# A change to a kernel

A Trainium2 kernel in raw Bass. Each change is traced through the code before it is run; then its result is given, and at the end why.

## The inputs

From the reference program:

~~~python
D_MODEL = 1024
BATCH = 1
SEQ = 512
DEPTH = 1
N_HEADS = 16
HEAD_DIM = 64
N_KV_GROUPS = 4
HEADS_PER_GROUP = N_HEADS // N_KV_GROUPS
CMP_BLOCK = 32
CMP_STRIDE = 16
CMP_HIDDEN = 256
SEL_BLOCK = 64
N_SELECT = 16
WINDOW = 512
NSA_Q_BLOCK = 64
FORCE = 1e4
CONV_DIM = D_MODEL
CONV_WIDTH = 3
N_MEM = 256
MEM_HEADS = 4
MEM_HEAD_DIM = D_MODEL // MEM_HEADS
REL_BUCKETS = 32
REL_MAX_DIST = 128
D_FF = 2816
EPS = 1e-6
NEG = -1e30
NSA_WIDTH = N_HEADS * HEAD_DIM
KV_WIDTH = N_KV_GROUPS * HEAD_DIM
MEM_WIDTH = MEM_HEADS * MEM_HEAD_DIM
IN_SPLITS = (NSA_WIDTH, 6 * KV_WIDTH, 3 * N_HEADS, 3 * CONV_DIM, MEM_WIDTH, 3 * D_MODEL)
IN_WIDTH = NSA_WIDTH + 6 * KV_WIDTH + 3 * N_HEADS + 3 * CONV_DIM + MEM_WIDTH + 3 * D_MODEL
CHUNK = 64
SWA_HEADS = 16
SWA_KV_HEADS = 2
SWA_HEAD_DIM = 64
SWA_GROUP = SWA_HEADS // SWA_KV_HEADS
SWA_WINDOW = 128
SWA_WIN_CHUNKS = SWA_WINDOW // CHUNK
SWA_BLOCK = 128
GLA_HEADS = 4
GLA_KEY_DIM = D_MODEL // 2
GLA_VAL_DIM = D_MODEL
def setup_inputs(seed=0):
    out = dict(first_inputs(seed))
    for name, value in second_inputs(seed + 1).items():
        if name != "x":
            out[name + "_2"] = value
    return out
def setup_inputs(seed=0):
    import zlib
    import numpy as np
    out = dict(_drawn_inputs(seed))
    spreads = {}
    factors = {'q_norm_g': 8.0,
     'k_norm_g': 8.0,
     'cmp_pe_k': 8.0,
     'cmp_pe_v': 4.072,
     'conv_b': 5.011,
     'mem_norm_g': 8.0,
     'mem_q_norm_g': 8.0,
     'mem_k_norm_g': 8.0,
     'ffn2_norm_g': 2.673,
     'norm_mix_w_2': 4.821,
     'b_gate_2': 8.0,
     'attn_sinks_2': 8.0,
     'gla_gate_b_2': 4.805,
     'gla_norm_w_2': 8.0,
     'norm_mem_q_w_2': 8.0,
     'norm_mem_kv_w_2': 8.0,
     'norm_ffn_w_2': 15.332,
     'norm_final_w_2': 8.06}
    for name, (base, spread) in spreads.items():
        noise = np.random.default_rng([zlib.crc32(name.encode()), seed]).standard_normal(out[name].shape)
        drawn = base * np.exp(spread * noise) if base else spread * noise
        out[name] = __import__('jax').numpy.asarray(drawn.astype(out[name].dtype))
    for name, factor in factors.items():
        out[name] = (out[name] * factor).astype(out[name].dtype)
    return out
~~~

## The kernel

This version passes the check below. Parts that the changes do not touch are left out, as marked.

~~~python
from contextlib import ExitStack
from itertools import chain
import numpy as np
import concourse.bass as bass
from concourse import mybir
F32 = mybir.dt.float32
F32R = mybir.dt.float32r
ALU = mybir.AluOpType
ACT = mybir.ActivationFunctionType
AX = mybir.AxisListType
P = 128
S = 512
D = 1024
FF = 2816
HF = FF // 2
KD = D // P
# ... lines 17 to 19 left out
ARENA = 28928
C_ID, C_INV, C_SEL, C_C1024, C_C256, C_ANY, C_END = 0, 128, 256, 258, 259, 260, 261
# ... lines 22 to 55 left out
for _name, _k in (("g1", 8), ("gmix", 8), ("g2", 8), ("gmem", 8), ("cw", 24), ("cb", 8), ("gq", 1), ("gk", 1),
                  ("gmq", 2), ("gmk", 2), ("gmix2", 8), ("bg2", 16), ("ggla", 2), ("gmemq2", 8),
                  ("gmemkv2", 8), ("gf2", 8), ("gfin", 8), ("pek", 16), ("pev", 16), ("sink", 16)):
    VECS[_name] = (_n, _k)
# ... lines 60 to 68 stand in the diff
        self.handle, self.value, self.reached = handle, 0, {}
    def tick(self, *items, by=1):
        self.value += by
        for item in items:
            self.reached[item] = self.value
        return self.handle, by
    def at(self, item):
        return self.handle, self.reached.get(item, 0)
class Once:
    def __init__(self, eng):
        self.eng, self.met = eng, {}
    def wait_ge(self, handle, value):
        if value > self.met.get(handle.name, 0):
            self.met[handle.name] = value
            self.eng.wait_ge(handle, value)
class Count:
    def then_inc(self, handle, by):
        return self
    def wait_ge(self, handle, value):
        return self
# ... lines 89 to 92 left out
class Banks:
# ... lines 94 to 98 left out
    def use(self, role, item, hold=False):
# ... lines 100 to 105 left out
        before, self.owner[b] = self.owner[b], item
        self.of[item] = self.aps[b]
        if hold:
            self.held.add(b)
        return self.aps[b], before
    def let_go(self, item):
        self.held.discard(self.owner.index(item))
# ... lines 113 to 118 stand in the diff
        self.kind, self.number, self.tiles = kind, number, tiles
        self.pt = number % 2
        self.more = more
class Job:
    def __init__(self, steps, after=()):
        self.steps, self.after, self.ready, self.done = steps, after, 0.0, False
WIDE = dict(wide=24, memv=12, cmp=7, sv=13, mk2=13, mv2=13)
SMALL = dict(widestat=2, widefin=2, sqstat=4, sqfin=4, skstat=4, skfin=4, cscore=16, cturn=2, hturn=1, kc1=2, vc=1, gn=2,
             gdec=8, gvt=2, gkt=2, gcum=5, gnorm=2, gspread=2, nstat=2, nspread=2, mk2s=1)
class Work:
    def __init__(self):
        self.items, self.units, self.heads, self.tiles = [], [], [], []
# ... lines 131 to 138 stand in the diff
        return len(self.units) - 1
# ... lines 140 to 146 stand in the diff
            job.ready = self.spent + (wanted or 0)
            return
        job.done = True
    def able(self, jobs):
# ... lines 151 to 164 left out
    def catch_up(self, n=None):
        now, self.later[:n] = self.later[:n], []
        for item in now:
            item()
    def first_merge(self, m):
        new = m not in self.merged
        self.merged.add(m)
        return new
def order():
# ... lines 174 to 188 stand in the diff
                if f == 0 and (m in (4, 7, 10) if h == 0 else m in (1, 4, 7)):
                    w.add("table_out", tables.pop(0))
                if h:
                    w.step(jobs)
            for m in range(KD):
                a = w.unit(wo, h * KD + m, 6 * P)
                b = w.unit(wo, h * KD + m, 5 * P, 6 * P)
                w.add_units("ffo", (f, h, m), [a, b])
# ... lines 197 to 203 stand in the diff
        for k in range(8):
            w.add("memnorm", i, k)
            if k % 2:
                yield
        w.add("memstat", i)
        yield
    def conv(groups):
# ... lines 211 to 230 left out
    def attend(heads, jobs, total=0, lag=5, vlag=3):
# ... lines 232 to 335 left out
    def memory_branch():
# ... lines 337 to 357 left out
        heads = []
        for h in range(4):
# ... lines 360 to 370 left out
            def after(h=h):
# ... lines 372 to 382 left out
    def one(*item):
        return lambda: w.add(*item)
    def both(f, g):
        def call():
            f()
            g()
        return call
    def sparse_branch(left):
# ... lines 391 to 396 left out
        heads, own = [], {}
        for g in range(4):
# ... lines 399 to 410 left out
            for r in range(4):
                for a in range(2):
                    p, q = r // 2, 2 * (r % 2) + a
                    at, more = {}, {}
# ... lines 415 to 422 left out
                    if q == 3:
                        def before(p=p, g=g):
                            w.lin("sgate", 2 * g + p, name="w_merge", j=2 * g + p)
                        def after(p=p, g=g, n=len(w.heads) + len(heads)):
# ... lines 427 to 429 left out
                        more = dict(before=before, after=after)
# ... lines 431 to 435 left out
    def project_out(name, pj, nxt, jobs):
        w.add("banks", OPEN)
        for k in range(KD):
# ... lines 439 to 445 stand in the diff
    def gla():
        w.lin("alr", name="w_alr", j=0)
        yield
# ... lines 449 to 492 left out
    def second_mixer():
# ... lines 494 to 512 left out
        heads = []
        for g in range(4):
# ... lines 515 to 518 left out
            for r in range(4):
                more = dict(at={0: prepare}) if r == 0 else {}
# ... lines 521 to 542 left out
    def mem2_keys():
        for q in range(2):
            w.lin("mk2", q, name="w_mk2", j=q)
        w.add("mk2s")
# ... lines 547 to 578 stand in the diff
    project_out("w_out", 0, 2, [])
    ffn(1, 2, "f2_in", "f2_in", "f2_out", 0, 2 * KF, 3, [])
    w.add("spill", 1)
    second_mixer()
# ... lines 583 to 594 left out
def build(nc, A, out):
    stack = ExitStack()
    w = order()
    unit = w.units
    def sb(name, shape, dt=F32):
        return stack.enter_context(nc.sbuf_tensor("t_" + name, shape, dt))[:]
    vec = sb("vec", [P, NVEC])
    relx = sb("relx", [33, 16])
    negs = sb("negs", [P, 16])
    bg2 = sb("bg2", [P, 16])
# ... lines 605 to 607 left out
    def place(name, at, cols, dt=F32):
        assert at + cols <= ARENA + NRAW * UNIT
        return nc.alloc_sbuf_tensor_at("t_" + name, [P, cols], dt, offset=base + 4 * at)[:]
    def f32(ap):
        return ap.bitcast(F32)
    raw = [place(f"raw{i}", ARENA + i * UNIT, UNIT) for i in range(NRAW)]
    wlo = [place(f"wlo{i}", ARENA + i * UNIT, UNIT, F32R) for i in range(NRAW)]
    whi = [sb(f"whi{i}", [P, UNIT], F32R) for i in range(NHI)]
    XT = sb("XT", [P, KD, S])
    XH = sb("XH", [P, KD, S], F32R)
    XL = sb("XL", [P, KD, S], F32R)
    RB = sb("RB", [P, S])
    cst = sb("cst", [P, C_END])
    T = [sb(f"tmp{i}", [P, S]) for i in range(5)]
    FX = place("FX", 0, 5632)
# ... lines 623 to 627 left out
    MK = [place(f"MK{q}", 5120 + 2048 * q, 2048, F32R).rearrange("p (k n) -> p k n", k=8) for q in range(2)]
    MV = [place(f"MV{q}", 9216 + 2048 * q, 2048, F32R).rearrange("p (k n) -> p k n", k=2) for q in range(2)]
    MQ = [[place(f"MQ{d}{q}", 13312 + 1024 * (2 * d + q), 1024, F32R).rearrange("p (k n) -> p k n", k=2) for q in range(2)]
          for d in range(2)]
    PM = place("PM", 17408, 4096, F32R)
    ZER = place("ZER", 21504, 256)
# ... lines 634 to 643 left out
    VS = place("VS", 5120, 5120, F32R).rearrange("p (a c j n) -> p a c j n", a=2, c=2, j=4)
# ... lines 645 to 676 left out
    VM = VM_.rearrange("p (c j n) -> p c j n", c=2, j=2)
    ZER2 = place("ZER2", 6400, 256)
    QM = place("QM", 6656, 2048, F32R).rearrange("p (h n) -> p h n", h=4)
    P2 = place("P2", 8704, 4096, F32R)
    OM = [place(f"OM{q}", 12800 + q * 1024, 1024, F32R).rearrange("p (k n) -> p k n", k=2) for q in range(2)]
# ... lines 682 to 685 left out
    gqn = sb("gqn", [P, 6])
# ... lines 687 to 690 left out
    banks = Banks([stack.enter_context(nc.psum_tensor(f"bank{i}", [P, 512], F32))[:] for i in range(8)])
# ... lines 692 to 695 left out
    def v(name, j=0, n=1):
        return vec[:, VECS[name][0] + j:VECS[name][0] + j + n]
# ... lines 698 to 701 left out
    OH, G = FX[0:33, 4096:4736], FX[0:16, 4736:5376]
# ... lines 703 to 711 left out
        return (pp2 if hd.kind in ("win", "mm2") else pp)[t % RING]
# ... lines 713 to 730 left out
    def sink(hd):
        return negs[:, 4 * hd.more["g"] + hd.more["r"]:4 * hd.more["g"] + hd.more["r"] + 1] if hd.kind == "win" else None
    def signal(name):
        return Signal(stack.enter_context(nc.semaphore("s_" + name)))
    full = signal("bank_full")
    w_hi, w_lo = signal("weight_hi"), signal("weight_lo")
    x_hi, x_lo = signal("operand_hi"), signal("operand_lo")
    evac, copied = signal("bank_evacuated"), signal("bank_copied")
# ... lines 739 to 744 stand in the diff
    d_b = [signal(f"d_b{i}") for i in range(KD)]
    d_o = [signal(f"d_o{i}") for i in range(KD)]
    d_c, d_vec, d_rel, d_oh, d_w2, d_g = (signal("d_" + n) for n in ("c", "vec", "rel", "oh", "w2", "g"))
    d_tb = [signal(f"d_tb{r}") for r in range(4)]
# ... lines 749 to 760 left out
    def norm_r(ni):
        return rn[:, 8 * ni:8 * ni + 4], rn[:, 8 * ni + 4:8 * ni + 8]
    NT = {("n", i): 4 for i in range(7)}
    def pe_program(e):
        on = Once(e)
        banks.begin()
        def mm(o, l, r, start, stop):
            return e.matmul(o, l, r, start=start, stop=stop, skip_group_check=True)
        def three(o, lh, ll, rh, rl, start, stop):
            mm(o, lh, rh, start, False)
            mm(o, lh, rl, False, False)
            return mm(o, ll, rh, False, stop)
        def take(role, item, hold=False):
            b, before = banks.use(role, item, hold)
            if before is not None:
                on.wait_ge(*freed(before))
            return b
        def weights(n):
# ... lines 779 to 784 stand in the diff
        def dense(item, n, xh, xl, ready, role="d", cols=S, nk=KD, k0=0, first=True, last=True):
            b = take(role, item) if first else banks[item]
            hi, lo = weights(n)
            for k in range(nk):
# ... lines 789 to 796 left out
        def natural(items, n, q, nq, xh, xl, ready, cols, per, role="d"):
            bs = [take(role, item, nq > 1) if q == 0 else banks[item] for item in items]
            hi, lo = weights(n)
            for i, b in enumerate(bs):
# ... lines 801 to 805 left out
                done = [items[i]] if q == nq - 1 else []
# ... lines 807 to 809 left out
        def set_banks(rings):
            banks.rings = rings
        def spread(item, r, nt, h0, h1, role="s"):
            b = take(role, item)
            n = h1 - h0
            wd = P // n
            for i in range(nt):
                for h in range(n):
                    f = mm(b[wd * h:wd * h + wd, i * P:(i + 1) * P],
                           r[:, i, h0 + h:h0 + h + 1].to_broadcast([P, wd]), ident, True, True)
            f.then_inc(*full.tick(item))
        def stat(item, parts, nt, g, sel, role="s"):
            b = take(role, item)
            n = len(parts) * g
            o = b[:, 0:nt * n].rearrange("p (i h) -> p i h", i=nt)
            for q, ap in enumerate(parts):
                for i in range(nt):
                    f = mm(o[:, i, q * g:(q + 1) * g], ap[:, i * P:(i + 1) * P], sel, True, True)
            f.then_inc(*full.tick(item))
# ... lines 829 to 846 stand in the diff
        def conv(m, part, n):
            dense(("conv", m, part), n, *X, ("n", 1))
        def convg(m, n):
            dense(("convg", m), n, *X, ("n", 1))
# ... lines 851 to 855 left out
        def widestat(what, h):
            b = take("s", ("widestat", what, h))
            on.wait_ge(*curve.at(("wsq", what, h, 1)))
# ... lines 859 to 870 left out
        def score(t):
# ... lines 872 to 890 left out
            elif hd.kind == "win":
# ... lines 892 to 894 left out
                l = QS2[g % 2][:, r, s]
                k0 = max(i - 1, 0) * P
                mm(o, l, KS2[:, g // 2, 0, k0:(i + 1) * P], True, False)
# ... lines 898 to 905 stand in the diff
            f.then_inc(*full.tick(("score", t)))
        def turn(t):
            hd, i = w.tiles[t]
            wd = width(hd, i)
            b = take("tp", ("turn", t))
            on.wait_ge(*scaled.at(t))
# ... lines 912 to 914 left out
        def values(n):
# ... lines 916 to 929 left out
            if hd.kind == "spa":
                g, r, a, p, q = (hd.more[x] for x in "grapq")
                first, final = q == 0, q == 3
# ... lines 933 to 967 left out
        def cmp(q, j, n):
            b = take("d", ("cmp", q), True) if j == 0 else banks[("cmp", q)]
            hi, lo = weights(n)
# ... lines 971 to 1071 left out
        def gq(h, n):
# ... lines 1073 to 1096 left out
        def gstate(h, p):
# ... lines 1098 to 1109 left out
            for c in (2 * p, 2 * p + 1) if p < 4 else ():
                s = slice((c % 2) * 64, (c % 2) * 64 + 64)
                b = take("kv", ("gkvs", h, c))
                mm(b[:, 0:256], KDt[s, c // 2, :], VN[s, c // 2, :], True, True).then_inc(*full.tick(("gkvs", h, c)))
# ... lines 1114 to 1123 left out
        def mk2(q, n):
            dense(("mk2", q), n, *MX2, ("m", 1), cols=256)
        def mk2s():
            on.wait_ge(*calc.at(("mr", 1)))
            spread(("mk2s",), mem_r(1)[0].unsqueeze(2), 2, 0, 1)
        def mv2(j, n):
# ... lines 1130 to 1145 stand in the diff
                  sgate=sgate, po=po, ka=ka, va=va, vas=vas, qa=qa, gout=gout, gateu=gateu, alr=alr, gkt=gkt, gvt=gvt,
                  gq=gq, gdec=gdec, gkv=gkv, gcum=gcum, gstate=gstate, gnorm=gnorm, gg=gg, gspread=gspread, mk2=mk2,
                  mk2s=mk2s, mv2=mv2, mq2=mq2, mmo=mmo)
        for (kind, *args), _ in w.items:
            if kind in do:
                do[kind](*args)
    def act_program(e):
        on = Once(e)
        def copy(o, i, **how):
            return e.activation(o, i, ACT.Copy, **how)
        def split(n):
            width = unit[n][2]
# ... lines 1158 to 1163 stand in the diff
            else:
                on.wait_ge(*evac.at(("xt", ni, k)))
# ... lines 1166 to 1171 stand in the diff
            e.activation(o, XT[:, k, :], ACT.Square).then_inc(*curve.tick(("nsq", ni, k)))
        def rel():
            e.dma_start(w2s, A["w2s"]).then_inc(*d_w2.tick(0, by=16))
        def table_out(k):
            on.wait_ge(*evac.at(("rel", 1)))
            e.dma_start(gs.rearrange("h (p m) -> h p m", m=641)[:, 16 * k:16 * k + 16, 0:640],
                        G.unsqueeze(1).to_broadcast([16, 16, 640])).then_inc(*d_g.tick(k, by=16))
        def memload(i):
# ... lines 1180 to 1182 left out
            for k in range(8):
                e.dma_start((MEM, MEM2)[i][:, k, :], A[("memT", "memT2")[i]][k * P:(k + 1) * P, :]).then_inc(*d_m[k].tick(i, by=16))
        def memnorm(i, k):
            on.wait_ge(*d_m[k].at(i))
            on.wait_ge(*d_vec.at(0))
            x, a = (MEM, MEM2)[i][:, k, :], (MA, MA2)[i]
            copy((MX, MX2)[i][0][:, k, :], x, scale=v(("gmem", "gmemkv2")[i], k)).then_inc(*x_hi.tick(("m", i, k)))
            if k >= 3:
                on.wait_ge(*calc.at(("macc", i, k - 2)))
            e.activation(a[1 + k % 2] if k else a[0], x, ACT.Square).then_inc(*curve.tick(("msq", i, k)))
        def ffg(f, h, m):
# ... lines 1194 to 1200 left out
        def spill(i):
# ... lines 1202 to 1204 left out
        def convg(m, n):
# ... lines 1206 to 1241 left out
        def gate(item, g, bias=0.0):
# ... lines 1243 to 1296 left out
        def stack_q(x, ht, o, item):
            hr = ht.bitcast(F32R)
            copy(hr, x).then_inc(*copied.tick(("ht", item)))
            on.wait_ge(*copied.at(("ht", item)))
            for h in range(2):
                copy(o[0:64, h, :], ht[64 * h:64 * h + 64, :]).then_inc(*x_hi.tick(item))
        def double_k(x, ht, o, item, n=S):
# ... lines 1304 to 1375 left out
        def oa(m):
# ... lines 1377 to 1379 left out
        def om(m):
# ... lines 1381 to 1411 left out
        def gg(h, q, n):
            on.wait_ge(*evac.at(("ggx", h, q)))
            on.wait_ge(*d_s[2 * h + q].at(1))
            e.activation(XT[:, 2 * h + q, :], T[2 + q], ACT.Tanh, scale=0.5).then_inc(*curve.tick(("ggs", h, q)))
        def osplit(m):
            on.wait_ge(*evac.at(("og", m)))
            on.wait_ge(*full.at(("values", WIN0 + 15)))
            copy(OGH[:, m, :], XT[:, m, :]).then_inc(*x_hi.tick(("oa", 1, m)))
        def mk2d(q):
            on.wait_ge(*evac.at(("mk2x", q)))
            if q:
                on.wait_ge(*x_hi.at(("mk2", 0)))
                on.wait_ge(*x_lo.at(("mk2", 0)))
            double_k(T[2][:, 256:512], T[3], KM[:, 2 * q:2 * q + 2], ("mk2", q), n=256)
        def mv2s():
            for i in range(2):
                on.wait_ge(*full.at(("mv2", i)))
                on.wait_ge(*zeroed.at("mem2"))
                src = banks[("mv2", i)][:, 0:256].rearrange("p (g d) -> p g d", g=4)
                o = VM[:, 0, i, 64:576].rearrange("p (g d) -> p g d", g=4)[:, :, 0:64]
                value_halves(o, src, mem_r(1)[0][:, i:i + 1], ("mv2", i))
        def mq2s(q):
            on.wait_ge(*evac.at(("mq2x", q)))
# ... lines 1435 to 1451 stand in the diff
                n += 1
            if kind in do:
                do[kind](*args)
    def dve_program(e):
        on = Once(e)
        parts = {}
        def split(n):
            width = unit[n][2]
            on.wait_ge(*w_hi.at(n))
            e.tensor_tensor(wlo[n % NRAW][:, 0:width], raw[n % NRAW][:, 0:width], f32(whi[n % NHI][:, 0:width]),
                            ALU.subtract).then_inc(*w_lo.tick(n))
        def low(o, x, hi, item, *more):
            on.wait_ge(*x_hi.at(item))
            e.tensor_tensor(o, x, f32(hi), ALU.subtract).then_inc(*x_lo.tick(item, *more))
        def low_scaled(o, x, scale, hi, item, *more):
            on.wait_ge(*x_hi.at(item))
            e.scalar_tensor_tensor(o, x, scale, f32(hi), ALU.mult, ALU.subtract).then_inc(*x_lo.tick(item, *more))
        def newton(R, x, y, h, a, dst, result, mul=None):
            e.tensor_scalar(y.bitcast(I32), x.bitcast(I32), -0.5, GUESS, ALU.mult, ALU.add).then_inc(*calc.tick(("nw", R, 0)))
            e.tensor_scalar(h, x, -0.5, None, ALU.mult).then_inc(*calc.tick(("nw", R, 1)))
            for k in range(2, 11, 3):
# ... lines 1473 to 1477 left out
                o, done = (dst, result) if k == 8 and mul is None else (y, ("nw", R, k + 2))
                e.scalar_tensor_tensor(o, a, 1.5, y, ALU.add, ALU.mult).then_inc(*calc.tick(done))
# ... lines 1480 to 1482 left out
        def rsqrt(R, bank, nt, n, dst, result, mul=None):
# ... lines 1484 to 1490 left out
            else:
                r1, r2 = (x.unsqueeze(2).to_broadcast([P, nt, n]) for x in mul)
                e.tensor_tensor(s[4], src, r2, ALU.mult).then_inc(*evac.tick(("rs4", R), ("free", bank)))
                on.wait_ge(*evac.at(("rs4", R)))
# ... lines 1495 to 1503 stand in the diff
                e.tensor_tensor(T[4], T[4], T[2 + k % 2], ALU.add).then_inc(*calc.tick(("nacc", ni, k)))
        def nstat(ni):
            r, r2 = norm_r(ni)
            rsqrt(("n", ni), ("nstat", ni), 4, 1, r.unsqueeze(2), ("r", ni))
            on.wait_ge(*calc.at(("r", ni)))
            e.tensor_tensor(r2, r, r, ALU.mult).then_inc(*calc.tick(("r2", ni)))
        def nspread(ni):
            on.wait_ge(*full.at(("nspread", ni)))
            e.tensor_copy(RB, banks[("nspread", ni)]).then_inc(*evac.tick(("rb", ni), ("free", ("nspread", ni))))
            on.wait_ge(*evac.at(("rb", ni)))
        def memnorm(i, k):
# ... lines 1515 to 1517 left out
            on.wait_ge(*curve.at(("msq", i, k)))
# ... lines 1519 to 1521 left out
        def memstat(i):
# ... lines 1523 to 1526 left out
        def times(o, item, done, free=True):
            on.wait_ge(*full.at(item))
            e.tensor_tensor(o, banks[item], RB, ALU.mult).then_inc(*evac.tick(done, ("free", item)))
        def ffg(f, h, m):
# ... lines 1531 to 1535 left out
            e.tensor_tensor(a, s, a, ALU.mult).then_inc(*calc.tick(("ffg", f, h, m)))
            low(GL[:, m, :], a, GH[:, m, :], ("g", f, h, m))
        def ffo(f, h, m, n, n2):
            item = ("ffo", f, h, m)
            on.wait_ge(*full.at(item))
            done = [("xt", (1, 3, 6)[f], m)] if h else []
            e.scalar_tensor_tensor(XT[:, m, :], banks[item], HALF[f], XT[:, m, :], ALU.mult, ALU.add).then_inc(
                *evac.tick(("free", item), *done))
        def conv(m, part, n):
# ... lines 1545 to 1549 left out
        def tap(m, k):
# ... lines 1551 to 1717 left out
        def stack_q(x, ht, o, item):
            on.wait_ge(*copied.at(("ht", item)))
            for h in range(2):
                s = slice(64 * h, 64 * h + 64)
                e.tensor_tensor(o[64:128, h, :], x[s, :], ht[s, :], ALU.subtract).then_inc(*x_lo.tick(item))
        def double_k(x, ht, o, item, n=S):
# ... lines 1724 to 1842 left out
            e.scalar_tensor_tensor(GQ, banks[("gq", h)], P ** -0.5, RB, ALU.mult, ALU.mult).then_inc(
                *evac.tick(("gqx", h), ("free", ("gq", h))))
# ... lines 1845 to 1884 left out
                e.scalar_tensor_tensor(XT[:, m, :], banks[("go", h, q)], gqn[:, 4 + q:5 + q], T[2 + q], ALU.mult, ALU.mult).then_inc(
                    *evac.tick(("gp", m), ("free", ("go", h, q))))
# ... lines 1887 to 1903 left out
        def mk2d(q):
            on.wait_ge(*full.at(("mk2", q)))
            if q:
                on.wait_ge(*x_lo.at(("mk2", 0)))
            e.tensor_tensor(T[2][:, 256:512], banks[("mk2", q)][:, 0:256], T[2][:, 0:256], ALU.mult).then_inc(
                *evac.tick(("mk2x", q), ("free", ("mk2", q))))
            double_k(T[2][:, 256:512], T[3], KM[:, 2 * q:2 * q + 2], ("mk2", q), n=256)
        def mem2zero():
            on.wait_ge(*full.at(("gspread", 3)))
            e.memset(ZER2, 0.0)
            e.memset(f32(VM_), 0.0).then_inc(*zeroed.tick("mem2"))
            on.wait_ge(*zeroed.at("mem2"))
        def mv2s():
            for i in range(2):
                src = banks[("mv2", i)][:, 0:256].rearrange("p (g d) -> p g d", g=4)
                hi, lo = (VM[:, c, i, 64:576].rearrange("p (g d) -> p g d", g=4)[:, :, 0:64] for c in range(2))
                low_scaled(lo, src, mem_r(1)[0][:, i:i + 1], hi, ("mv2", i), ("free", ("mv2", i)))
        def mq2s(q):
# ... lines 1922 to 1944 stand in the diff
                  skstat=skstat, skfin=skfin, skput=skput, svs=svs, csoft=csoft, cnorm=cnorm, cturn=cturn, msplit=msplit, po=po,
# ... lines 1946 to 1952 stand in the diff
                n += 1
            if kind in do:
                do[kind](*args)
    def pool_program(e):
        on = Once(e)
        def scale(t):
# ... lines 1959 to 1962 left out
            if hd.kind == "spa":
                on.wait_ge(*calc.at(("gn",)))
                k = 3 * (4 * hd.more["g"] + hd.more["r"]) + 1 + hd.more["a"]
                e.tensor_scalar(p, p, r, gn[:, i, k:k + 1], ALU.mult, ALU.mult).then_inc(*scaled.tick(t))
            else:
                e.tensor_scalar(p, p, r, None, ALU.mult).then_inc(*scaled.tick(t))
        def hidzero():
            on.wait_ge(*full.at(("memv", 1, 1)))
            for q in range(2):
                e.memset(hk[2 * q], 0.0)
                e.memset(hk[2 * q + 1], 0.0).then_inc(*cleared.tick("hid"))
# ... lines 1974 to 1979 left out
        do = dict(scale=scale, hidzero=hidzero, sparsezero=sparsezero)
# ... lines 1981 to 1983 left out
    def sp_program(e):
        on = Once(e)
        def load(n):
            name, j, width, off = unit[n]
            on.wait_ge(*full.at(("u", n - NRAW)))
            if name == "w_gkv":
                h, c = j
                for k in range(2):
                    e.dma_start(raw[n % NRAW].rearrange("p (q k c) -> p q k c", q=4, k=2)[:, :, k, :],
                                A[name][4 * h:4 * h + 4, :, k * 384 + c * P:k * 384 + (c + 1) * P].rearrange("q p c -> p q c")).then_inc(
                        *d_raw[n % NRAW].tick(n, by=16))
            else:
                e.dma_start(raw[n % NRAW][:, 0:width], A[name][j, :, off:off + width]).then_inc(*d_raw[n % NRAW].tick(n, by=16))
        def table(g, r):
# ... lines 1998 to 2003 left out
            e.dma_start(TB[r], bass.AP(gs.tensor, (4 * g + r) * SK + 127, [[640, P], [1, 512]])).then_inc(*d_tb[r].tick(g, by=16))
        def msplit(pj, k):
            on.wait_ge(*x_lo.at(("mg", pj, k)))
            e.dma_start(XT[:, k, :], xs[k * P:(k + 1) * P, :]).then_inc(*d_b[k].tick(pj, by=16))
# ... lines 2008 to 2020 stand in the diff
                load(n)
                n += 1
            if kind in do:
                do[kind](*args)
        for k in range(KD):
            on.wait_ge(*d_o[k].at(0))
# ... lines 2027 to 2033 left out
    for (kind, *args), _ in w.items:
        key = {"nstat": ("n", *args), "memstat": ("m", *args), "widestat": ("w", *args), "sqstat": ("sq", *args),
               "skstat": ("sk", *args), "gnorm": ("gl", *args)}.get(kind)
        if key:
# ... lines 2038 to 2044 stand in the diff
    for s in signals:
        s.value = 0
    block = stack.enter_context(nc.Block())
# ... lines 2048 to 2053 left out
def kernel(**inputs):
# ... lines 2055 to 2061 left out
    def rows(w, per):
        k, m = w.shape
        return np.ascontiguousarray(w.reshape(k // (per * P), per, P, m).transpose(0, 2, 1, 3)).reshape(-1, P, per * m)
# ... lines 2065 to 2069 left out
    kv = w[:, 1024:2560]
# ... lines 2071 to 2099 left out
    vecs = {
        "g1": col(x["ffn1_norm_g"]), "gmix": col(x["mix_norm_g"]), "g2": col(x["ffn2_norm_g"]), "gmem": col(x["mem_norm_g"]),
        "cw": col(x["conv_w"]), "cb": col(x["conv_b"]),
        "gq": np.tile(x["q_norm_g"].reshape(64, 1), (2, 1)), "gk": np.tile(x["k_norm_g"].reshape(64, 1), (2, 1)),
# ... lines 2104 to 2107 left out
        "sink": np.tile(x["attn_sinks_2"].reshape(1, 16), (P, 1)),
    }
    for k, (_, n) in VECS.items():
# ... lines 2111 to 2113 left out
    arrays, A = {}, {}
    for k, a in d.items():
        arrays[f"in_{k}"] = np.ascontiguousarray(a)
        A[k] = nc.dram_tensor(f"in_{k}", a.shape, F32, kind="ExternalInput").ap()
# ... lines 2118 to 2121 left out
~~~

## The check

Each version is built for the chip and then run in the instruction-level simulator with its race detector on. The run must end, and the outputs must be finite and agree with the reference within bounds. A version can fail by a data race, a semaphore race, a deadlock, NaN or inf, wrong values, a read of memory that it has not written, or a refusal by the build. The simulator fills memory that was never written with NaN and refuses most reads of bytes that still belong to an earlier tile.

## Change 1, to the kernel above

~~~diff
--- before.py
+++ after.py
@@ -60,9 +60,11 @@
     _n += _k
 NVEC = _n
 UNIT = 1024
+EACH = (0, 5)
 EARLY = 2
 RING = 6
 NHI = 3
+WARM = 6
 NRAW = 4
 class Signal:
     def __init__(self, handle):
@@ -113,6 +115,7 @@
     def __getitem__(self, item):
         return self.of[item]
 OPEN = {"d": (0, 1, 2, 3, 4, 5), "s": (6, 7)}
+WIDE_OPEN = dict.fromkeys(("d", "s", "tp", "kv", "go", "ov"), (0, 1, 2, 3, 4, 5, 6, 7))
 HEADA = dict.fromkeys(("d", "s", "sc", "tp", "kv", "go"), (0, 1, 2, 3, 4, 5)) | {"ov": (6, 7)}
 class Head:
     def __init__(self, kind, number, tiles, **more):
@@ -131,8 +134,9 @@
         self.merged = set()
         self.later = []
         self.spent = 0.0
+        self.both = 0
     def add(self, *item):
-        self.items.append((item, len(self.units)))
+        self.items.append((item, len(self.units) - self.both))
         self.spent += 7 * (item[2] > 0) + 2 * (item[2] < 4) if item[0] == "gstate" else SMALL.get(item[0], 0)
     def unit(self, name, j, width=UNIT, off=0):
         self.units.append((name, j, width, off))
@@ -140,7 +144,7 @@
     def lin(self, kind, *args, name, j, **how):
         self.add_units(kind, args, [self.unit(name, j, **how)])
     def add_units(self, kind, args, ns):
-        self.items.append(((kind, *args, *ns), len(self.units)))
+        self.items.append(((kind, *args, *ns), len(self.units) - self.both))
         self.spent += 13 if args[:1] == ("k",) else WIDE.get(kind, 24)
     def run(self, job):
         for wanted in job.steps:
@@ -174,15 +178,31 @@
     w = Work()
     tables = list(range(8))
     def ffn(f, ni, wa, wb, wo, oa, ob, nxt, jobs):
+        late = []
         for h in range(2):
             for m in range(KF):
                 first = h == 0 and m == 0
+                if first and ni in EACH:
+                    n, n2 = w.unit(wa, oa), w.unit(wb, ob)
+                    w.both = 1
+                    w.add_units("pair", (f,), [n, n2])
+                    for k in range(KD):
+                        w.add("normsq", ni, k)
+                    w.both = 0
+                    late = [one("ffg", f, h, 0)]
+                    continue
                 w.lin("ffa", f, h, m, name=wa, j=oa + h * KF + m)
+                if late:
+                    w.add("nstat", ni)
                 if first:
                     w.add("nstat", ni)
                 w.lin("ffb", f, h, m, name=wb, j=ob + h * KF + m)
-                if first:
+                if first or late:
                     w.add("nspread", ni)
+                while late:
+                    late.pop()()
+                    if f == 0:
+                        w.add("relload")
                 w.add("ffg", f, h, m)
                 if f == 0 and h == 0 and m == 3:
                     w.add("rel")
@@ -197,7 +217,11 @@
                 if f == 0 and h == 0 and m in (2, 5):
                     w.add("table_out", tables.pop(0))
                 if h:
-                    w.add("norm", nxt, m)
+                    norm(nxt, m)
+    def norm(ni, k):
+        w.add("norm", ni, k)
+        if ni not in EACH:
+            w.add("normsq", ni, k)
     def mem_norm(i):
         w.add("memload", i)
         yield
@@ -439,7 +463,7 @@
             w.add("msplit", pj, k)
         for m in range(KD):
             w.lin("po", pj, m, name=name, j=m)
-            w.add("norm", nxt, m)
+            norm(nxt, m)
             if m < 6:
                 w.step(jobs)
         w.merged.clear()
@@ -547,32 +571,39 @@
         for q in range(2):
             w.add("mk2d", q)
         yield
-        for j in range(2):
-            w.lin("mv2", j, name="w_mv2", j=j)
-        w.add("mv2s")
-        yield
     def memory2(nxt):
-        for q in range(2):
-            w.lin("mq2", q, name="w_mq2", j=q)
-            if q == 0:
-                w.add("nstat", 4)
-                w.add("nspread", 4)
-            w.add("mq2s", q)
-        heads = []
-        for h in range(4):
-            more = dict(after=lambda h=h: w.add("om", h // 2)) if h % 2 else {}
-            heads.append(Head("mm2", h, range(4), h=h, **more))
+        w.lin("mq2", 0, name="w_mq2", j=0)
+        w.add("nstat", 4)
+        w.lin("mv2", 0, name="w_mv2", j=0)
+        w.add("nspread", 4)
+        w.add("mq2s", 0)
+        w.lin("mq2", 1, name="w_mq2", j=1)
+        def first_out():
+            w.add("om", 0)
+            n.append(w.unit("w_mmo", 0))
+            w.later += [lambda: None] * 2 + [one("mmo", m, n[0], 0) for m in range(3)]
+        n = []
+        at = [{2: lambda: w.lin("mv2", 1, name="w_mv2", j=1), 3: both(one("mv2s"), one("mq2s", 1))}, {}, {}, {}]
+        after = [{}, dict(after=first_out), {}, dict(after=one("om", 1))]
         w.add("banks", HEADA)
-        attend(heads, [])
+        attend([Head("mm2", h, range(4), h=h, at=at[h], **after[h]) for h in range(4)], [])
+        w.catch_up()
         w.add("banks", OPEN)
+        n.append(w.unit("w_mmo", 1))
+        w.both = 1
+        for m in range(3, 6):
+            w.add("mmo", m, n[m // 4], 0)
         for m in range(KD):
-            if m % 4 == 0:
-                n = w.unit("w_mmo", m // 4)
-            w.add("mmo", m, n)
-            w.add("norm", nxt, m)
+            if m > 4:
+                w.both = 0
+            if m > 5:
+                w.add("mmo", m, n[1], 0)
+            w.add("mmo", m, n[m // 4], 1)
+            if m:
+                norm(nxt, m - 1)
+        norm(nxt, KD - 1)
     w.add("banks", OPEN)
-    for k in range(KD):
-        w.add("norm", 0, k)
+    w.add("start")
     ffn(0, 0, "f1_in", "f1_in", "f1_out", 0, 2 * KF, 1, [Job(mem_norm(0))])
     w.add("spill", 0)
     sparse_branch(memory_branch())
@@ -739,6 +770,7 @@
     curve, calc, scaled = signal("curve_applied"), signal("vector_done"), signal("rows_scaled")
     zeroed, cleared = signal("zeroed"), signal("cleared")
     d_raw = [signal(f"d_raw{i}") for i in range(NRAW)]
+    d_half = [signal(f"d_half{i}") for i in range(4)]
     d_x = [signal(f"d_x{i}") for i in range(KD)]
     d_m = [signal(f"d_m{i}") for i in range(KD)]
     d_s = [signal(f"d_s{i}") for i in range(KD)]
@@ -779,6 +811,10 @@
             on.wait_ge(*w_hi.at(n))
             on.wait_ge(*w_lo.at(n))
             return whi[n % NHI], wlo[n % NRAW]
+        def first_half(n):
+            on.wait_ge(*w_hi.at((n, 0)))
+            on.wait_ge(*w_lo.at((n, 0)))
+            return whi[n], wlo[n]
         def operand(item):
             on.wait_ge(*x_hi.at(item))
             on.wait_ge(*x_lo.at(item))
@@ -829,18 +865,33 @@
         def nstat(ni):
             on.wait_ge(*calc.at(("nacc", ni, 7)))
             on.wait_ge(*d_c.at(0))
-            stat(("nstat", ni), [T[4]], 4, 1, cst[:, C_C1024:C_C1024 + 1])
+            stat(("nstat", ni), [T[4]], 4, 1, cst[:, C_C1024:C_C1024 + 1], "d" if ni in EACH else "s")
         def memstat(i):
             on.wait_ge(*calc.at(("macc", i, 7)))
             stat(("memstat", i), [(MA, MA2)[i][0]], 2, 1, cst[:, C_C1024:C_C1024 + 1])
         def nspread(ni):
             on.wait_ge(*calc.at(("r", ni)))
-            spread(("nspread", ni), norm_r(ni)[0].unsqueeze(2), 4, 0, 1)
+            spread(("nspread", ni), norm_r(ni)[0].unsqueeze(2), 4, 0, 1, "d" if ni in EACH else "s")
         X = (XH, XL)
         def ffa(f, h, m, n):
             dense(("ffa", f, h, m), n, *X, ("n", (0, 2, 5)[f]))
         def ffb(f, h, m, n):
             dense(("ffb", f, h, m), n, *X, ("n", (0, 2, 5)[f]))
+        def start():
+            on.wait_ge(*zeroed.at("mem"))
+            b = take("d", ("start",))
+            for _ in range(WARM):
+                mm(b[:, 0:256], ZER[:, 0:P], ZER, True, True)
+        def pair(f, n, n2):
+            a, b = take("s", ("ffa", f, 0, 0)), take("s", ("ffb", f, 0, 0))
+            for k in range(KD):
+                c = slice(k * P, (k + 1) * P)
+                operand(("n", (0, 2, 5)[f], k))
+                for o, unit in ((a, n), (b, n2)):
+                    hi, lo = weights(unit) if f or k > 3 else first_half(unit)
+                    done = three(o, hi[:, c], lo[:, c], XH[:, k, :], XL[:, k, :], k == 0, k == KD - 1)
+                    if k == KD - 1:
+                        done.then_inc(*full.tick(("ffa" if unit == n else "ffb", f, 0, 0), ("u", unit)))
         def ffo(f, h, m, n, n2):
             dense(("ffo", f, h, m), n, GH, GL, ("g", f, h), nk=6, last=False)
             dense(("ffo", f, h, m), n2, GH, GL, ("g", f, h), nk=5, k0=6, first=False)
@@ -898,8 +949,8 @@
                 f = mm(o, l, KS2[:, g // 2, 1, k0:(i + 1) * P], False, True)
             else:
                 h = hd.more["h"]
-                operand(("mq2", 1))
-                operand(("mk2", 1))
+                operand(("mq2", h // 2))
+                operand(("mk2", h // 2))
                 l = QM[:, h, s]
                 mm(o, l, KM[:, h, 0, :], True, False)
                 f = mm(o, l, KM[:, h, 1, :], False, True)
@@ -1130,16 +1181,16 @@
             natural([("mv2", i) for i in range(2)], n, j, 2, *MX2, ("m", 1), 256, 4)
         def mq2(q, n):
             dense(("mq2", q), n, *X, ("n", 4))
-        def mmo(m, n):
+        def mmo(m, n, k):
             hi, lo = weights(n)
-            b = take("d", ("mmo", m))
-            operand(("om", 0))
-            operand(("om", 1))
-            for k in range(2):
-                c = slice((2 * (m % 4) + k) * P, (2 * (m % 4) + k + 1) * P)
-                f = three(b, hi[:, c], lo[:, c], OM[0][:, k, :], OM[1][:, k, :], k == 0, k == 1)
-            f.then_inc(*full.tick(("mmo", m), *([("u", n)] if m % 4 == 3 else [])))
-        do = dict(banks=set_banks, nstat=nstat, nspread=nspread, memstat=memstat, ffa=ffa, ffb=ffb, ffo=ffo, conv=conv,
+            b = banks[("mmo", m)] if k else take("d", ("mmo", m), True)
+            operand(("om", k))
+            c = slice((2 * (m % 4) + k) * P, (2 * (m % 4) + k + 1) * P)
+            f = three(b, hi[:, c], lo[:, c], OM[0][:, k, :], OM[1][:, k, :], k == 0, k == 1)
+            if k:
+                f.then_inc(*full.tick(("mmo", m), *([("u", n)] if m % 4 == 3 else [])))
+                banks.let_go(("mmo", m))
+        do = dict(banks=set_banks, nstat=nstat, nspread=nspread, memstat=memstat, start=start, pair=pair, ffa=ffa, ffb=ffb, ffo=ffo, conv=conv,
                   convg=convg, wide=wide, widestat=widestat, widefin=widefin, memv=memv, mgate=mgate, score=score,
                   turn=turn, values=values, rel=rel, kvc=kvc, cmp=cmp, hturn=hturn, kc1=kc1, kc2=kc2, vc=vc, ng=ng, gn=gnt, sq=sq,
                   sqstat=sqstat, sqfin=sqfin, sk=sk, skstat=skstat, skfin=skfin, sv=sv, cscore=cscore, cnorm=cnorm, cturn=cturn,
@@ -1158,6 +1209,21 @@
             on.wait_ge(*d_raw[n % NRAW].at(n))
             on.wait_ge(*full.at(("u", n - NHI)))
             copy(whi[n % NHI][:, 0:width], raw[n % NRAW][:, 0:width]).then_inc(*w_hi.tick(n))
+        def half(n, h):
+            c = slice(512 * h, 512 * h + 512)
+            on.wait_ge(*d_half[2 * n + h].at(0))
+            copy(whi[n][:, c], raw[n][:, c]).then_inc(*w_hi.tick(*((n,) if h else ((n, 0),))))
+        def start():
+            half(0, 0)
+            norm(0, 0)
+            half(1, 0)
+            norm(0, 1)
+            norm(0, 2)
+            half(0, 1)
+            norm(0, 3)
+            half(1, 1)
+            for k in range(4, KD):
+                norm(0, k)
         def norm(ni, k):
             if ni == 0:
                 on.wait_ge(*d_x[k].at(0))
@@ -1166,6 +1232,7 @@
             if GAIN[ni]:
                 on.wait_ge(*d_vec.at(0))
                 copy(XH[:, k, :], XT[:, k, :], scale=v(GAIN[ni], k)).then_inc(*x_hi.tick(("n", ni, k)))
+        def normsq(ni, k):
             if k >= 3:
                 on.wait_ge(*calc.at(("nacc", ni, k - 2)))
             o = T[2 + k % 2] if k else T[4]
@@ -1435,17 +1502,18 @@
             if q:
                 on.wait_ge(*x_hi.at(("mq2", 0)))
                 on.wait_ge(*x_lo.at(("mq2", 0)))
-            stack_q(T[2], T[3], QM[:, 2 * q:2 * q + 2, :], ("mq2", q))
-        e.dma_start(cst, A["cst"]).then_inc(*d_c.tick(0, by=16))
-        e.dma_start(relx, A["relx"]).then_inc(*d_rel.tick(0, by=16))
-        e.dma_start(OH, A["onehot"]).then_inc(*d_oh.tick(0, by=16))
-        do = dict(norm=norm, memload=memload, memnorm=memnorm, ffg=ffg, spill=spill, convg=convg,
+            stack_q(T[0], T[1], QM[:, 2 * q:2 * q + 2, :], ("mq2", q))
+        def relload():
+            e.dma_start(relx, A["relx"]).then_inc(*d_rel.tick(0, by=16))
+            e.dma_start(OH, A["onehot"]).then_inc(*d_oh.tick(0, by=16))
+        e.dma_start(vec, A["vec"]).then_inc(*d_vec.tick(0, by=16))
+        do = dict(start=start, relload=relload, norm=norm, normsq=normsq, memload=memload, memnorm=memnorm, ffg=ffg, spill=spill, convg=convg,
                   wide=wide, widefin=widefin, memvs=memvs, mgate=mgate, sgate=sgate,
                   gateu=gateu, weigh=weigh, turn=turn, rel=rel, table_out=table_out, cmp=cmp, kc1=kc1, kc2=kc2, vc=vc, ng=ng, sq=sq,
                   sqfin=sqfin, sk=sk, skfin=skfin, skput=skput, svs=svs, csoft=csoft, cturn=cturn,
                   msplit=msplit, winzero=winzero, kaz=kaz, vas=vas, qa=qa, oa=oa, om=om, gdec=gdec, gexp=gexp, gln=gln, gcum=gcum, gvt=gvt,
                   gsq=gsq, gg=gg, osplit=osplit, mk2d=mk2d, mv2s=mv2s, mq2s=mq2s)
-        n = 0
+        n = 2
         for (kind, *args), upto in w.items:
             while n < min(upto - 1 + NHI, len(unit)):
                 split(n)
@@ -1495,9 +1563,31 @@
                 e.tensor_scalar(s[0], s[4], EPS, None, ALU.add).then_inc(*calc.tick(("rs0", R)))
                 on.wait_ge(*calc.at(("rs0", R)))
             newton(R, *s[0:4], dst, result, r1)
+        def half(n, h):
+            c = slice(512 * h, 512 * h + 512)
+            done = n if h else (n, 0)
+            on.wait_ge(*w_hi.at(done))
+            e.tensor_tensor(wlo[n][:, c], raw[n][:, c], f32(whi[n][:, c]), ALU.subtract).then_inc(*w_lo.tick(done))
+        def start():
+            half(0, 0)
+            norm(0, 0)
+            half(1, 0)
+            norm(0, 1)
+            norm(0, 2)
+            half(0, 1)
+            norm(0, 3)
+            half(1, 1)
+            for k in range(4, KD):
+                norm(0, k)
+            e.tensor_scalar(gqn[:, 0:1], v("gq"), -0.125, None, ALU.mult).then_inc(*calc.tick(("gqn", 0)))
+            e.tensor_scalar(gqn[:, 2:4], v("gmq", 0, 2), -1.0 / 16, None, ALU.mult).then_inc(*calc.tick(("gqn", 1)))
+            e.tensor_scalar(gqn[:, 4:6], v("ggla", 0, 2), 0.5, None, ALU.mult).then_inc(*calc.tick(("gqn", 2)))
+            e.tensor_scalar(negs, v("sink", 0, 16), -1.0, None, ALU.mult).then_inc(*calc.tick(("negs",)))
+            e.tensor_scalar(bg2, v("bg2", 0, 16), 0.5, None, ALU.mult).then_inc(*calc.tick(("bg2",)))
         def norm(ni, k):
             if GAIN[ni]:
                 low_scaled(XL[:, k, :], XT[:, k, :], v(GAIN[ni], k), XH[:, k, :], ("n", ni, k))
+        def normsq(ni, k):
             on.wait_ge(*curve.at(("nsq", ni, k)))
             if k:
                 on.wait_ge(*calc.at(("nacc", ni, k - 1)))
@@ -1922,23 +2012,19 @@
             on.wait_ge(*full.at(("mq2", q)))
             if q:
                 on.wait_ge(*x_lo.at(("mq2", 0)))
-            e.scalar_tensor_tensor(T[2], banks[("mq2", q)], -0.125, RB, ALU.mult, ALU.mult).then_inc(
+            e.scalar_tensor_tensor(T[0], banks[("mq2", q)], -0.125, RB, ALU.mult, ALU.mult).then_inc(
                 *evac.tick(("mq2x", q), ("free", ("mq2", q))))
-            stack_q(T[2], T[3], QM[:, 2 * q:2 * q + 2, :], ("mq2", q))
-        def mmo(m, n):
+            stack_q(T[0], T[1], QM[:, 2 * q:2 * q + 2, :], ("mq2", q))
+        def mmo(m, n, k):
+            if k == 0:
+                return
             on.wait_ge(*full.at(("mmo", m)))
             e.tensor_tensor(XT[:, m, :], banks[("mmo", m)], XT[:, m, :], ALU.add).then_inc(
                 *evac.tick(("free", ("mmo", m)), ("xt", 5, m)))
         def final(k):
             e.scalar_tensor_tensor(XT[:, k, :], XT[:, k, :], v("gfin", k), RB, ALU.mult, ALU.mult).then_inc(*evac.tick(("final", k)))
         e.memset(ZER, 0.0).then_inc(*zeroed.tick("mem"))
-        on.wait_ge(*d_vec.at(0))
-        e.tensor_scalar(gqn[:, 0:1], v("gq"), -0.125, None, ALU.mult).then_inc(*calc.tick(("gqn", 0)))
-        e.tensor_scalar(gqn[:, 2:4], v("gmq", 0, 2), -1.0 / 16, None, ALU.mult).then_inc(*calc.tick(("gqn", 1)))
-        e.tensor_scalar(gqn[:, 4:6], v("ggla", 0, 2), 0.5, None, ALU.mult).then_inc(*calc.tick(("gqn", 2)))
-        e.tensor_scalar(negs, v("sink", 0, 16), -1.0, None, ALU.mult).then_inc(*calc.tick(("negs",)))
-        e.tensor_scalar(bg2, v("bg2", 0, 16), 0.5, None, ALU.mult).then_inc(*calc.tick(("bg2",)))
-        do = dict(norm=norm, nstat=nstat, nspread=nspread, memnorm=memnorm, memstat=memstat, ffg=ffg, ffo=ffo, conv=conv, tap=tap, cmerge=cmerge,
+        do = dict(start=start, norm=norm, normsq=normsq, nstat=nstat, nspread=nspread, memnorm=memnorm, memstat=memstat, ffg=ffg, ffo=ffo, conv=conv, tap=tap, cmerge=cmerge,
                   convg=convg, widestat=widestat, widefin=widefin, memvs=memvs, mgate=mgate, sgate=sgate,
                   gateu=gateu, mmerge=mmerge, smerge=smerge, gmerge=gmerge, weigh=weigh, scale=scale, rest=rest,
                   rel=rel, kvc=kvc, cround=cround, cmp=cmp, hturn=hturn, kc2=kc2, vc=vc, ng=ng, gn=gnt, sqstat=sqstat, sqfin=sqfin,
@@ -1946,7 +2032,7 @@
                   winzero=winzero, kaz=kaz, vaf=vaf, vas=vas, qa=qa, oa=oa, om=om, alr=alr, gq=gq, gkv=gkv, gdec=gdec, gone=gone, glog=glog, ggate=ggate,
                   gkt=gkt, gstate=gstate, gg=gg, gsq=gsq, gnorm=gnorm, gfin=gfin, osplit=osplit, mk2s=mk2s, mk2d=mk2d,
                   mem2zero=mem2zero, mv2s=mv2s, mq2s=mq2s, mmo=mmo, final=final)
-        n = 0
+        n = 2
         for (kind, *args), upto in w.items:
             while n < min(upto - 1 + NHI, len(unit)):
                 split(n)
@@ -2008,13 +2094,24 @@
         def final(k):
             on.wait_ge(*evac.at(("final", k)))
             e.dma_start(out[k * P:(k + 1) * P, :], XT[:, k, :]).then_inc(*d_o[k].tick(0, by=16))
-        e.dma_start(vec, A["vec"]).then_inc(*d_vec.tick(0, by=16))
-        n = 0
-        for k in range(KD):
+        def rows(k):
             e.dma_start(XT[:, k, :], A["xT"][k * P:(k + 1) * P, :]).then_inc(*d_x[k].tick(0, by=16))
-            if k % 2 == 0 and n < NRAW:
-                load(n)
-                n += 1
+        def half(n, h):
+            name, j, _, _ = unit[n]
+            c = slice(512 * h, 512 * h + 512)
+            e.dma_start(raw[n][:, c], A[name][j, :, c]).then_inc(*d_half[2 * n + h].tick(0, by=16))
+        half(0, 0)
+        rows(0)
+        half(1, 0)
+        rows(1)
+        rows(2)
+        half(0, 1)
+        rows(3)
+        half(1, 1)
+        for k in range(4, KD):
+            rows(k)
+        e.dma_start(cst, A["cst"]).then_inc(*d_c.tick(0, by=16))
+        n = 2
         do = dict(table=table, msplit=msplit, final=final)
         for (kind, *args), upto in w.items:
             while n < min(upto + NRAW, len(unit)):
@@ -2038,7 +2135,7 @@
             slot[key] = len(slot) % 4
     def rsq_out(R, nt, n):
         return sn[slot[R]][:, 5, 0:nt * n].rearrange("p (i h) -> p i h", i=nt)
-    signals = [full, w_hi, w_lo, x_hi, x_lo, evac, copied, curve, calc, scaled, zeroed, cleared, *d_raw, *d_x, *d_m, *d_s, *d_b, *d_o,
+    signals = [full, w_hi, w_lo, x_hi, x_lo, evac, copied, curve, calc, scaled, zeroed, cleared, *d_raw, *d_half, *d_x, *d_m, *d_s, *d_b, *d_o,
                d_c, d_vec, d_rel, d_oh, d_w2, d_g, *d_tb, d_mask, d_gc, d_lrw]
     for program in (pe_program, act_program, dve_program, pool_program, sp_program):
         program(Count())
~~~

### Trace

1. Hunks in order.
- Constants: `EACH`, `WARM`, an unused `WIDE_OPEN`, and `self.both`, which lowers an item's unit count.
- `ffn`: for ni 0 and 5, both first units go into one `pair`, `normsq` follows it, and ffg 0 is delayed.
- `norm` is split into `norm` and `normsq`.
- `memory2`: both mv2 units and `mv2s` move here, mq2s(1) moves into the attention, and mmo is split by k with held banks.
- New `start` item, and `d_half[4]`.
- PE: `first_half`, roles for `nstat`/`nspread`, `start`, `pair`, score operands by h // 2, `mmo(m, n, k)`.
- ACT and DVE: `half`, `start`, `normsq`, mq2s on T[0]/T[1], and `n = 2`. ACT also gains `relload` and the vec load.
- SP: half loads, row loads, cst, and `n = 2`. The reset list gains `d_half`.

2. First weights. SP sends unit 0 and 1 halves on `d_half[2 * n + h]`, indices 0 to 3, one increment of 16 each. ACT copies each half after that wait. The `w_hi` ticks run (0,0)=1, (1,0)=2, 0=3, 1=4. DVE repeats the same sequence on `w_lo`. `raw` and `wlo` share bytes, and DVE subtracts in place only after `w_hi`, so ACT has finished reading. In `pair`, k = 0 to 3 cover columns 0 to 511 and wait for (n,0). k = 4 to 7 call `weights(unit)` and wait for ticks 3 and 4. The columns agree.

3. Does anything touch units 0 or 1 twice? All three programs start at `n = 2`. At item `start`, upto is 0, so ACT and DVE loop while n < 2 and do nothing. SP loads 2 and 3 with waits of value 0. `load(4)` waits for ("u", 0), which `pair` ticks. `d_raw[0]` is first used by unit 4, so its counts are clean.

4. Split deadlock at pair. For f = 0, len is 2 and both is 1, so upto is 1 and the splits run to n < 3. split(2) waits for u(-1) = 0. At ffa m = 1, upto is 3: split(3) waits u0 and split(4) waits u1. Both come from `pair`, whose operands were produced in `start`. No cycle.

5. Vec. DVE no longer waits for `d_vec`. Its first vec read is `low_scaled`, after `x_hi` for ("n",0,0). ACT gives that tick only after `on.wait_ge(*d_vec.at(0))`, provided GAIN[0] is set; the GAIN list is left out, but the `g1` vector exists for it. The gqn, negs and bg2 operations follow in the same DVE program, after `norm(0, 7)`. The order is transitive.

6. Warm matmuls. Six matmuls read ZER after `zeroed.at("mem")`, with shapes [128,128] and [128,256] into 256 columns of one bank. The next owner finds `before` = ("start",), for which nothing ticks a free. The body of `freed` is left out; with `reached.get(item, 0)` it yields no wait. The next writer is PE too, and the Trainium skill says matmuls start and complete in program order, so PSUM writes land in issue order. Nobody reads the zeros.

7. Statistics after the pair. ACT `normsq` reads XT after `norm` of the same k waited for d_x or for evac of xt. The T[2], T[3] and T[4] rotation keeps `nacc` k-2. For ni = 5 ACT has waited for all eight mmo evacuations before writing T[4], so earlier readers in the attention are behind it. PE: pair in banks 6 and 7, then ffa 1, nstat, ffb 1 and nspread from the "d" ring. ffg 0 runs after nspread on DVE, so RB is new. It frees 6 and 7, and no "s" user stands before it in the printed order.

8. relload. It is issued after ffg 0 for f = 0, while `rel` is added at m = 3. Its target OH held data from program start until rel before, so nothing else wrote there earlier. `d_rel` and `d_oh` keep one increment each. cst moves to SP, and PE `nstat` waits for `d_c` before using it; the later `ident` use follows that.

9. memory2 units. Call mv2(1)'s unit V, so mq2(1) is V-1. At mv2 1, splits reach V+2, which waits for u(V-1), already issued on PE. `first_out` makes V+1 (w_mmo 0), and splits reach V+3, waiting for V: done. w_mmo 1 is V+2 with both = 1, so no new split. At m = 5 both is 0 and split(V+4) waits for u(V+1), ticked by mmo(3, ., 1), which stands earlier and needs only om. For the f = 2 pair, len is V+5 and upto is V+4. split(V+5) waits for u(V+2), ticked at m = 7. It closes.

10. Held banks. mmo 0 to 2 hold three of 0 to 5 in the attention and leave three. After OPEN, mmo 3 to 5 hold the other three. All six are held, yet the next item is mmo(0, ., 1), which reuses its own bank and calls `let_go`. At m = 6 a bank is free. Within `three`, start is set only at k = 0 and stop at k = 1, one group per bank, so no `first_mm` clears a live sum.

11. Could a score wait on mq2(1)'s bank too early? Two banks are held for mv2 until mv2(1), and a score soon after may be the one to take it. The evacuation is mq2s(1) at tile 3. If the `at` action precedes the score, DVE reaches mq2s(1) without needing score 3. The `attend` lines are left out, but `at={0: prepare}` for the window heads needs the action first, since it prepares operands of tile 0. This leans to no cycle.

12. mq2s on T[0]/T[1]. For q = 1, ACT waits for `x_hi` and `x_lo` of ("mq2", 0), and DVE for `x_lo`, which implies the ACT copy of T[0] ended. Earlier users of T[0] and T[1] precede po and norm 4, on which mq2 depends. Whether attention steps of the first tiles use T[0] is not printed.

13. Score operands. Heads 0 and 1 read QM[:, 0:2] and KM[:, 0:2], written by q = 0. Heads 2 and 3 read those of q = 1. `h // 2` matches. Similarly OM[.][:, k] is guarded by ("om", k).

14. mv2 later. It reads MX2 once QM and possibly P2 have been written. MX2's address is left out, so overlap cannot be excluded. `pp2` is shared with the window heads. The values lag is 5 at least, so mv2s at tile 3 comes before the first values. VM was zeroed earlier, and ACT still waits for `zeroed.at("mem2")`.

15. Weighing. No printed line yields a fault. The riskiest new access is `pair` reading whi/wlo by halves, closed by `first_half` with `w_hi.at((n, 0))` and `w_lo.at((n, 0))`. The remaining doubt is the unseen placement of MX2 and the order in `attend`. The forecast is a pass.

Verdict before the run: it passes the check (chance of passing: 77 in 100).

### Result

The version passed the check. It also gave the right result on a Trainium2 chip.

## Why change 1 passed

A near version failed with a semaphore race:

~~~text
SemaphoreRace: Activation (I-14188) waits for semaphore $112 s_d_raw0 >= 16, which can be met by SP (I-23688) (incremented it to 16) and also by SP (I-23693) (incremented it to 32): on hardware the wait may pass after either.
~~~

From that version to this one:

~~~diff
--- before.py
+++ after.py
@@ -771,4 +771,5 @@
     zeroed, cleared = signal("zeroed"), signal("cleared")
     d_raw = [signal(f"d_raw{i}") for i in range(NRAW)]
+    d_half = [signal(f"d_half{i}") for i in range(4)]
     d_x = [signal(f"d_x{i}") for i in range(KD)]
     d_m = [signal(f"d_m{i}") for i in range(KD)]
@@ -1211,5 +1212,5 @@
         def half(n, h):
             c = slice(512 * h, 512 * h + 512)
-            on.wait_ge(*d_raw[n].at((n, h)))
+            on.wait_ge(*d_half[2 * n + h].at(0))
             copy(whi[n][:, c], raw[n][:, c]).then_inc(*w_hi.tick(*((n,) if h else ((n, 0),))))
         def start():
@@ -2099,5 +2100,5 @@
             name, j, _, _ = unit[n]
             c = slice(512 * h, 512 * h + 512)
-            e.dma_start(raw[n][:, c], A[name][j, :, c]).then_inc(*d_raw[n].tick((n, h), by=16))
+            e.dma_start(raw[n][:, c], A[name][j, :, c]).then_inc(*d_half[2 * n + h].tick(0, by=16))
         half(0, 0)
         rows(0)
@@ -2135,5 +2136,5 @@
     def rsq_out(R, nt, n):
         return sn[slot[R]][:, 5, 0:nt * n].rearrange("p (i h) -> p i h", i=nt)
-    signals = [full, w_hi, w_lo, x_hi, x_lo, evac, copied, curve, calc, scaled, zeroed, cleared, *d_raw, *d_x, *d_m, *d_s, *d_b, *d_o,
+    signals = [full, w_hi, w_lo, x_hi, x_lo, evac, copied, curve, calc, scaled, zeroed, cleared, *d_raw, *d_half, *d_x, *d_m, *d_s, *d_b, *d_o,
                d_c, d_vec, d_rel, d_oh, d_w2, d_g, *d_tb, d_mask, d_gc, d_lrw]
     for program in (pe_program, act_program, dve_program, pool_program, sp_program):
~~~

The tightest place is the start. SP issues `half(0, 0)` and later `half(0, 1)` with nothing waiting between them, and ACT copies columns 0 to 511 before the second half is needed. The line that keeps this right is `e.dma_start(raw[n][:, c], A[name][j, :, c]).then_inc(*d_half[2 * n + h].tick(0, by=16))`. Each of the four transfers has its own semaphore, so 16 can only mean that this half has landed.

The near version ticked `d_raw[n]` with both halves. Its message names Activation I-14188 waiting for `s_d_raw0 >= 16`, which SP I-23688 (to 16) or I-23693 (to 32) can meet. These are the two halves of unit 0. The rule is in the message and in the Trainium skill's DMA page: two DMAs in flight on one semaphore can fill each other's count, and issue order does not order completion.

In the kernel before the change, `load(n)` first waits for `full.at(("u", n - NRAW))`. That wait follows the use of the slot's earlier data, so transfers of two different units are never in flight on one `d_raw`. A `w_gkv` unit does send two transfers on one `d_raw`, but both tick the same item `n`, so the wait is for their full sum.

`*d_half` in `signals` resets the values after the counting pass. From there `w_hi` and `w_lo` ticks 1 to 4 guard the halves that `pair` reads.

The trace in hindsight. The forecast was right. Step 2 decided it, with `d_half` indices 0 to 3 and "one increment of 16 each". Step 2 did not say why one shared semaphore would fail, and step 15 named the `pair` reads as riskiest instead of the half loads. Left-out lines carried step 5 (`GAIN`), step 6 (`freed`), step 8 (earlier writes at `OH`), step 11 (`attend` order), step 12 (`T[0]` users) and step 14 (`MX2` placement). "The values lag is 5" in step 14 is also a guess: the signature prints `lag=5, vlag=3` and the body is not shown. The pass settles these doubts only for this build; the chip run gave the right result.

To carry over. When one load is cut into several DMAs that are in flight together and a consumer waits for a part, check that each part has its own semaphore, and that the new semaphore's count is reset with the others after a counting pass.
